# A change to a kernel

A Trainium2 kernel in Tile for eight cores. Each change is traced through the code before it is run; then its result is given, and at the end why.

## The inputs

From the reference program:

~~~python
D_MODEL = 4096
BATCH = 1
SEQ = 256
DEPTH = 1
HEAD_DIM = 128
N_HEADS = D_MODEL // HEAD_DIM
N_HEADS_A = N_HEADS // 2
N_HEADS_B = N_HEADS - N_HEADS_A
D_A = N_HEADS_A * HEAD_DIM
D_B = N_HEADS_B * HEAD_DIM
D_MIX = D_A + D_B
DILATED_PATTERNS = ((128, 1), (512, 4), (2048, 16))
Q_BLOCK = 128
NSA_KV_HEADS = 2
NSA_GROUP = N_HEADS_B // NSA_KV_HEADS
D_KV_B = NSA_KV_HEADS * HEAD_DIM
CMP_BLOCK = 32
CMP_STRIDE = 16
CMP_HIDDEN = 2 * HEAD_DIM
SLC_BLOCK = 64
SLC_TOP = 16
SLC_LOCAL = 2
WIN_B = 512
NORM_EPS = 1e-6
kernel_name = 'hybrid_dilated_nsa_block'
_drawn_inputs = setup_float32
def setup_float32(seed: int = 0) -> dict:
    key = jax.random.key(0)
    ks = jax.random.split(key, 14)
    d_in = sum(_in_widths())
    f = CMP_BLOCK * HEAD_DIM
    nrm = jax.random.normal
    return {
        'x': nrm(ks[0], (BATCH, SEQ, D_MODEL), jnp.float32),
        'norm_g': 1.0 + 0.02 * nrm(ks[1], (DEPTH, D_MODEL), jnp.float32),
        'w_in': nrm(ks[2], (DEPTH, D_MODEL, d_in), jnp.float32) * D_MODEL ** -0.5,
        'cmp_k_pe': 0.1 * nrm(ks[3], (DEPTH, CMP_BLOCK, HEAD_DIM), jnp.float32),
        'cmp_k_w1': nrm(ks[4], (DEPTH, f, CMP_HIDDEN), jnp.float32) * f ** -0.5,
        'cmp_k_w2': nrm(ks[5], (DEPTH, CMP_HIDDEN, HEAD_DIM), jnp.float32) * CMP_HIDDEN ** -0.5,
        'cmp_v_pe': 0.1 * nrm(ks[6], (DEPTH, CMP_BLOCK, HEAD_DIM), jnp.float32),
        'cmp_v_w1': nrm(ks[7], (DEPTH, f, CMP_HIDDEN), jnp.float32) * f ** -0.5,
        'cmp_v_w2': nrm(ks[8], (DEPTH, CMP_HIDDEN, HEAD_DIM), jnp.float32) * CMP_HIDDEN ** -0.5,
        'out_g_a': 1.0 + 0.02 * nrm(ks[9], (DEPTH, D_A), jnp.float32),
        'out_g_b': 1.0 + 0.02 * nrm(ks[10], (DEPTH, D_B), jnp.float32),
        'w_out': nrm(ks[11], (DEPTH, D_MIX, D_MODEL), jnp.float32) * D_MIX ** -0.5,
        'final_g': 1.0 + 0.02 * nrm(ks[12], (D_MODEL,), jnp.float32),
    }
def setup_float32(seed=0):
    import zlib
    import numpy as np
    out = dict(_drawn_inputs(seed))
    spreads = {}
    factors = {'norm_g': 3.205,
     'cmp_k_pe': 8.0,
     'out_g_a': 30.867,
     'out_g_b': 32.096,
     'final_g': 8.297,
     'cmp_v_pe': 5.465}
    for name, (base, spread) in spreads.items():
        noise = np.random.default_rng([zlib.crc32(name.encode()), seed]).standard_normal(out[name].shape)
        drawn = base * np.exp(spread * noise) if base else spread * noise
        out[name] = jnp.asarray(drawn.astype(out[name].dtype))
    for name, factor in factors.items():
        out[name] = (out[name] * factor).astype(out[name].dtype)
    return out
def setup_inputs():
    return {k: jnp.asarray(v).astype(jnp.bfloat16) for k, v in setup_float32(0).items()}
~~~

## The kernel

This version passes the check below.

~~~python
import math
import numpy as np
import concourse.bass as bass
from concourse import mybir
from concourse.libnrt import PhysicalAddress, get_dma_mask_from_physical, logical_to_physical_core_id
F32 = mybir.dt.float32
BF16 = mybir.dt.bfloat16
ALU = mybir.AluOpType
ACT = mybir.ActivationFunctionType
AX = mybir.AxisListType
ET = mybir.EngineType
NEG = -1.0e30
EPS = 1e-6
QA, KA, VA, ZA, QB, KV, ZB, GB = 0, 2048, 4096, 6144, 8192, 10240, 11776, 13824
CORES = ("core_a", "core_b", "hbm")
def input_shard_spec():
    return {
        "x": (None, None, CORES),
        "norm_g": (None, CORES),
        "cmp_k_pe": (None, CORES, None),
        "cmp_k_w1": (None, CORES, None),
        "cmp_v_pe": (None, CORES, None),
        "cmp_v_w1": (None, CORES, None),
        "out_g_a": (None, CORES),
        "out_g_b": (None, CORES),
        "w_out": (None, None, CORES),
        "final_g": (CORES,),
    }
def _slopes():
    sl = (2.0 ** (-8.0 * np.arange(1, 17) / 16)).astype(np.float32).reshape(8, 1, 2)
    return np.ascontiguousarray(np.broadcast_to(sl, (8, 128, 2)))
def kernel(tc, ins, outs):
    nc = tc.nc
    x, w_in, w_out, out = ins["x"], ins["w_in"], ins["w_out"], outs[0]
    sl_np = _slopes()
    sl_d = nc.inline_tensor(sl_np, name="slope_const")
    pe_, dve, act, pool, sp = nc.tensor, nc.vector, nc.scalar, nc.gpsimd, nc.sync
    groups = [list(range(8))]
    with (
        tc.sbuf_pool(name="sb", bufs=1) as sb,
        tc.sbuf_pool(name="wp", bufs=33) as wp,
        tc.sbuf_pool(name="tmp", bufs=3) as tp,
        tc.psum_pool(name="ps", bufs=8) as pp,
        tc.manual_schedule(),
    ):
        def bank(dt=F32):
            t = pp.tile([128, 512 if dt == F32 else 1024], dt, name="bank", tag="bank")
            return t
        xn = sb.tile([128, 2, 512], BF16, name="xn")
        ng = sb.tile([128, 4], BF16, name="ng")
        x_s = [sb.tile([128, 130 if p == 3 else 128], F32, name=f"x_s{p}") for p in range(4)]
        x_all = [sb.tile([128, 8, 130 if p == 3 else 128], F32, name=f"x_all{p}") for p in range(4)]
        idf = sb.tile([128, 128], F32, name="idf")
        idb = sb.tile([128, 128], BF16, name="idb")
        onesb = sb.tile([128, 128], BF16, name="onesb")
        rows = sb.tile([12, 128], BF16, name="rows")
        cols = sb.tile([128, 12], F32, name="cols")
        mA = sb.tile([128, 384], F32, name="mA")
        mC = sb.tile([128, 2, 15], F32, name="mC")
        cend = sb.tile([128, 2, 15], F32, name="cend")
        rvis = sb.tile([128, 2], F32, name="rvis")
        slp = sb.tile([128, 2], F32, name="slp")
        jrow = sb.tile([128, 384], F32, name="jrow")
        mB = sb.tile([128, 384], F32, name="mB")
        biasA = sb.tile([128, 2, 384], F32, name="biasA")
        biasB = sb.tile([128, 2, 384], F32, name="biasB")
        biasC = sb.tile([128, 2, 30], F32, name="biasC")
        warm = sb.tile([128, 512], BF16, name="warm")
        rr = sb.tile([128, 2], F32, name="rr")
        mhalf = sb.tile([128, 2], F32, name="mhalf")
        R = sb.tile([128, 256], F32, name="R")
        gates = sb.tile([128, 2, 6], F32, name="gates")
        w1 = sb.tile([128, 2, 4, 256], BF16, name="w1")
        w2 = sb.tile([128, 2, 2, 128], BF16, name="w2")
        gfin = sb.tile([128, 512], BF16, name="gfin")
        kv_s = sb.tile([128, 2, 192], BF16, name="kv_s")
        kv_all = sb.tile([128, 2, 1536], BF16, name="kv_all")
        kvg = sb.tile([128, 2, 4, 128], BF16, name="kvg")
        kwT = sb.tile([128, 2, 256], BF16, name="kwT")
        cT = sb.tile([128, 2, 2, 272], BF16, name="cT")
        rl = sb.tile([128, 2, 4, 30], BF16, name="rl")
        h_s = sb.tile([128, 120], F32, name="h_s")
        h_all = sb.tile([128, 8, 120], F32, name="h_all")
        kcmpT = sb.tile([128, 15], BF16, name="kcmpT")
        vcmp = sb.tile([128, 128], BF16, name="vcmp")
        qbT = sb.tile([128, 2, 256], BF16, name="qbT")
        qaT = sb.tile([128, 2, 256], BF16, name="qaT")
        kaT = sb.tile([128, 2, 256], BF16, name="kaT")
        va = sb.tile([128, 2, 256], BF16, name="va")
        I32 = mybir.dt.int32
        cntA, dist, dmod = biasA[:, 1, :], biasA[:, 0, :].bitcast(I32), biasB[:].bitcast(I32)
        oT = sb.tile([128, 4, 256], F32, name="oT")
        hitA = oT[:].rearrange("p a c -> p (a c)")[:, 0:384]
        y_s = [sb.tile([128, 130], F32, name=f"y_s{i}") for i in range(4)]
        y_all = [sb.tile([128, 8, 130], F32, name=f"y_all{i}") for i in range(4)]
        rab = sb.tile([128, 2, 2], F32, name="rab")
        tmpo = sb.tile([128, 2, 512], F32, name="tmpo")
        u_s = [sb.tile([128, 258], F32, name=f"u_s{i}") for i in range(2)]
        u_all = [sb.tile([128, 8, 258], F32, name=f"u_all{i}") for i in range(2)]
        shared = [t[:] for t in x_all] + [kv_all[:], h_all[:]] + [t[:] for t in y_all] + [t[:] for t in u_all]
        with tc.collective(replica_groups=groups, shared_outs=shared, sems=14) as cc:
            dve.memset(warm[:], 0.0)
            pool.memset(idf[:], 1.0)
            pool.affine_select(out=idf[:], in_=idf[:], pattern=[[-1, 128]], compare_op=ALU.is_equal,
                               fill=0.0, base=0, channel_multiplier=1)
            pool.tensor_copy(idb[:], idf[:])
            def after(inst, first, reason):
                tc.add_manual_dep(
                    inst.ins, first.ins.name,
                    mybir.DependencyInfo(mybir.DependencyClass.Sync, mybir.DependencyReason.DATA),
                    reason=reason)
            last = []
            DEPTH = 4
            def dma(out_ap, in_ap, paced=True):
                d = sp.dma_start(out=out_ap, in_=in_ap)
                if paced:
                    if len(last) >= DEPTH:
                        after(d, last[-DEPTH], "pace")
                    last.append(d)
                return d
            def kslice(t, i):
                return t.rearrange("(r q p) c -> q p r c", q=4, p=128)[i // 2, :, 4 * (i % 2):4 * (i % 2) + 4, :]
            def wtile():
                return wp.tile([128, 4, 262], BF16, name="wc", tag="wc")
            def wload(c0, i):
                t = wtile()
                dma(t[:, :, 0:256], kslice(w_in[0, :, bass.ds(c0, 256)], i))
                return t
            apid = act.partition_id()
            sp.dma_start(out=xn[:, :, 0:128], in_=x[0, :, 0:128].rearrange("(t p) c -> p t c", p=128))
            sp.dma_start(out=ng[:], in_=ins["norm_g"][0, :].rearrange("(k p) -> p k", p=128))
            sp.dma_start(out=xn[:, :, 128:512], in_=x[0, :, 128:512].rearrange("(t p) c -> p t c", p=128))
            pid = sp.partition_id()
            vpid = dve.partition_id()
            others = {ET.SP: sp.snap((pid + 7) >> 3)}
            vhalf = nc.s_assert_within(vpid >> 2, 0, 1, skip_runtime_bounds_check_because="core index is below 8")
            p256 = sp.snap(pid * 256)
            p192 = sp.snap(pid * 192 + KV)
            wA = [[wtile()], [], [], []]
            last.append(act.dma_start(out=wA[0][0][:, :, 0:256],
                                      in_=kslice(w_in[0, :, bass.ds(act.snap(apid * 192 + KV), 256)], 0)))
            act.dma_start(out=rows[0:2, :], in_=ins["out_g_a"][0, :].rearrange("(k p) -> k p", p=128))
            act.dma_start(out=rows[2:4, :], in_=ins["out_g_b"][0, :].rearrange("(k p) -> k p", p=128))
            act.dma_start(out=rows[4:8, :], in_=ins["cmp_k_pe"][0, :, :])
            act.dma_start(out=rows[8:12, :], in_=ins["cmp_v_pe"][0, :, :])
            wbank = bank()
            def warmup(n):
                for _ in range(n):
                    pe_.matmul(wbank[:], warm[:, 0:128], warm[:], start=True, stop=True)
            warmup(4)
            def xpiece(p):
                tx = bank(BF16)
                for tt in range(2):
                    pe_.transpose(tx[:, tt * 128:(tt + 1) * 128], xn[:, tt, p * 128:(p + 1) * 128], idb[:])
                return dve.tensor_tensor(out=x_s[p][:, 0:128].bitcast(BF16), in0=tx[:, 0:256],
                                         in1=ng[:, p:p + 1].to_broadcast([128, 256]), op=ALU.mult)
            ev0 = xpiece(0)
            warmup(1)
            for p in range(1, 4):
                xpiece(p)
            warmup(3)
            for tt in range(2):
                junk = tp.tile([128, 512], BF16, name="junk", tag="junk")
                act.activation(out=junk[:], in_=xn[:, tt, :], func=ACT.Square,
                               accum_out=x_s[3][:, 128 + tt:129 + tt])
            tpc = bank(BF16)
            def bcast(i, dst, src, pat, dep=None):
                inc = cc.remote_dma_broadcast_einops(dst, src, remote_sem=cc.sems[i], repeat=pat)
                if dep is not None:
                    after(cc.last_trigger, dep, "order on the DMA engines")
                cc.wait_inc(cc.sems[i], inc, acquire=[dst])
            for i in range(8):
                for a, c0 in enumerate((p192, p256 + QB, p256 + KA, p256 + QA)):
                    if i or a > 0:
                        wA[a].append(wload(c0, i))
                        if i == 0 and a == 2:
                            after(last[-1], ev0, "after the first piece")
                        if i == 4 and a == 1:
                            dma(slp[:], sl_d[bass.ds(pid, 1), :, :].rearrange("o p c -> p (o c)"), False)
            def consts_0():
                pool.memset(onesb[:], 1.0)
                pool.memset(mhalf[:], -0.5)
                pool.iota(jrow[:, 0:128], pattern=[[1, 128]], base=0, channel_multiplier=0,
                          allow_small_or_imprecise_dtypes=True)
                pool.iota(jrow[:, 128:384], pattern=[[1, 256]], base=0, channel_multiplier=0,
                          allow_small_or_imprecise_dtypes=True)
                pool.memset(mB[:], 0.0)
                pool.affine_select(out=mB[:, 0:128], in_=mB[:, 0:128], pattern=[[-1, 128]],
                                   compare_op=ALU.is_ge, fill=NEG, base=0, channel_multiplier=1)
                pool.affine_select(out=mB[:, 128:384], in_=mB[:, 128:384], pattern=[[-1, 256]],
                                   compare_op=ALU.is_ge, fill=NEG, base=128, channel_multiplier=1)
                pool.iota(dist[:, 0:128], pattern=[[-1, 128]], base=1024, channel_multiplier=1)
                pool.iota(dist[:, 128:384], pattern=[[-1, 256]], base=1024 + 128, channel_multiplier=1)
                pool.iota(cend[:], pattern=[[0, 2], [16, 15]], base=31, channel_multiplier=0,
                          allow_small_or_imprecise_dtypes=True)
                pool.memset(mC[:], 0.0)
                pool.affine_select(out=mC[:], in_=mC[:], pattern=[[128, 2], [-16, 15]], compare_op=ALU.is_ge, fill=NEG,
                                   base=-31, channel_multiplier=1)
                pool.memset(rvis[:], 1.0)
                pool.affine_select(out=rvis[:], in_=rvis[:], pattern=[[128, 2]], compare_op=ALU.is_ge, fill=0.0,
                                   base=-31, channel_multiplier=1)
            def xcast(p):
                bcast(p, x_all[p][:], x_s[p][:], "R p c -> S p R c", last_x[(0, 3, 11, 18)[p]] if p else None)
            last_x = list(last)
            xcast(0)
            consts_0()
            seqs = {"va": [], "zb": [], "za": []}
            g0 = sp.snap(pid * 6 + GB)
            for i in range(8):
                seqs["va"].append(wload(p256 + VA, i))
                dma(seqs["va"][i][:, :, 256:262], kslice(w_in[0, :, bass.ds(g0, 6)], i), False)
            dma(w2[:, 0], ins["cmp_k_w2"][0].rearrange("(i p) c -> p i c", p=128))
            dma(w1[:, 0], ins["cmp_k_w1"][0].rearrange("(i p) c -> p i c", p=128))
            dma(w1[:, 1], ins["cmp_v_w1"][0].rearrange("(i p) c -> p i c", p=128))
            for nm, off in (("za", ZA), ("zb", ZB)):
                for i in range(8):
                    seqs[nm].append(wload(p256 + off, i))
                    if nm == "za" and i == 3:
                        dma(w2[:, 1], ins["cmp_v_w2"][0].rearrange("(i p) c -> p i c", p=128))
            wo = []
            korder = [(br, h, r) for br in range(2) for h in range(2) for r in range(8)]
            for n in range(16):
                br, h, r = korder[2 * n]
                t = wtile()
                src = w_out[0, br * 2048:(br + 1) * 2048, :].rearrange("(r h p) c -> h p r c", h=2, p=128)
                dma(t[:].rearrange("p a b -> p (a b)")[:, 0:1024].rearrange("p (a b) -> p a b", a=2),
                    src[h, :, r:r + 2, :])
                wo.append(t)
                if n == 3:
                    dma(gfin[:], ins["final_g"][:].partition_broadcast(128))
            def xk(kt, lo=0, n=256):
                return x_all[kt // 8][:, kt % 8, lo // 2:(lo + n) // 2].bitcast(BF16)
            kvp, qbp, kap, qap = ([bank(), bank()] for _ in range(4))
            def rms_scale(dst, src, n):
                dve.tensor_scalar(out=dst, in0=src, scalar1=1.0 / n, scalar2=EPS, op0=ALU.mult, op1=ALU.add)
                pool.tensor_tensor(out=dst, in0=dst, in1=mhalf[:, 0:dst.shape[1]], op=ALU.pow)
            diag = sb.tile([128, 2, 2, 128], BF16, name="diag")
            rhl = sb.tile([128, 2, 2], F32, name="rhl")
            rhb = sb.tile([128, 2], BF16, name="rhb")
            SC = 128.0 ** -0.5
            for i in range(8):
                for j in range(4):
                    for tt in range(2):
                        pe_.matmul(kvp[tt][:, 0:192], xk(4 * i + j, tt * 128, 128), wA[0][i][:, j, 0:192],
                                   start=(4 * i + j == 0), stop=(4 * i + j == 31))
                if i == 0:
                    pe_.transpose(tpc[:, 0:12], rows[:], idb[0:12, 0:12])
                    dve.tensor_copy(cols[:], tpc[:, 0:12])
                    dve.tensor_scalar(out=cols[:, 0:4], in0=cols[:, 0:4], scalar1=0.5, scalar2=None, op0=ALU.mult)
                if i == 1:
                    dve.tensor_scalar(out=cntA, in0=dist, scalar1=1024.0 + 128.0, scalar2=None, op0=ALU.is_le)
                    for n, m in enumerate((3, 15)):
                        dve.tensor_scalar(out=dmod[:, n, :], in0=dist, scalar1=m, scalar2=None, op0=ALU.bitwise_and)
                        dve.tensor_scalar(out=hitA, in0=dmod[:, n, :], scalar1=0.0, scalar2=None, op0=ALU.is_equal)
                        dve.tensor_tensor(out=cntA, in0=cntA, in1=hitA, op=ALU.add)
                    dve.tensor_scalar(out=mA[:], in0=cntA, scalar1=0.5, scalar2=NEG, op0=ALU.is_lt, op1=ALU.mult)
                    dve.tensor_tensor(out=mA[:], in0=mA[:], in1=mB[:], op=ALU.add)
                    for edge, step in ((1.5, math.log(2.0)), (2.5, math.log(1.5))):
                        dve.tensor_scalar(out=hitA, in0=cntA, scalar1=edge, scalar2=step, op0=ALU.is_gt, op1=ALU.mult)
                        dve.tensor_tensor(out=mA[:], in0=mA[:], in1=hitA, op=ALU.add)
                for a, dst in ((1, qbp), (2, kap), (3, qap)):
                    if i == 7 and a == 3:
                        rp = bank()
                        for tt in range(2):
                            for p in range(2):
                                pe_.matmul(rp[:, tt * 128:(tt + 1) * 128], onesb[:], diag[:, p, tt, :],
                                           start=(p == 0), stop=(p == 1))
                    for j in range(4):
                        for h in range(2):
                            pe_.matmul(dst[h][:, 0:256], wA[a][i][:, j, h * 128:(h + 1) * 128], xk(4 * i + j),
                                       start=(4 * i + j == 0), stop=(4 * i + j == 31))
                    if i == 0 and a == 2:
                        for p in range(1, 4):
                            xcast(p)
                            if p == 1:
                                for t in u_all:
                                    pool.memset(t[:], 0.0)
                    if i == 6 and a == 1:
                        dve.tensor_reduce(out=rr[:], in_=x_all[3][:, :, 128:130].rearrange("p r t -> p t r"),
                                          axis=AX.X, op=ALU.add)
                        rms_scale(rr[:], rr[:], 4096.0)
                        dve.tensor_copy(rhb[:], rr[:])
                        dve.tensor_copy(rhl[:, 0, :], rhb[:])
                        dve.tensor_tensor(out=rhl[:, 1, :], in0=rr[:], in1=rhl[:, 0, :], op=ALU.subtract)
                        for p in range(2):
                            for tt in range(2):
                                dve.tensor_scalar(out=diag[:, p, tt, :], in0=idb[:], scalar1=rhl[:, p, tt:tt + 1],
                                                  scalar2=None, op0=ALU.mult)
                        for h in range(2):
                            dve.scalar_tensor_tensor(out=biasB[:, h, :], in0=jrow[:], scalar=slp[:, h:h + 1], in1=mB[:],
                                                     op0=ALU.mult, op1=ALU.add)
                            dve.scalar_tensor_tensor(out=biasA[:, h, :], in0=jrow[:], scalar=slp[:, h:h + 1], in1=mA[:],
                                                     op0=ALU.mult, op1=ALU.add)
                            dve.scalar_tensor_tensor(out=biasC[:, h, :], in0=cend[:].rearrange("p t c -> p (t c)"), scalar=slp[:, h:h + 1],
                                                 in1=mC[:].rearrange("p t c -> p (t c)"), op0=ALU.mult, op1=ALU.add)
                    if i == 7 and a == 1:
                        for tt in range(2):
                            act.activation(out=kv_s[:, tt, :], in_=kvp[tt][:, 0:192], func=ACT.Copy,
                                           scale=rr[:, tt:tt + 1])
                        bcast(4, kv_all[:].rearrange("p a (r c) -> p a r c", r=8), kv_s[:], "R p a c -> S p a R c")
            dve.tensor_copy(R[:], rp[:, 0:256])
            for h in range(2):
                for dst, src, sc in ((qaT, qap, SC), (kaT, kap, 1.0)):
                    dve.scalar_tensor_tensor(out=dst[:, h, :], in0=src[h][:, 0:256], scalar=sc, in1=R[:],
                                             op0=ALU.mult, op1=ALU.mult)
            for h in range(2):
                dve.scalar_tensor_tensor(out=qbT[:, h, :], in0=qbp[h][:, 0:256], scalar=SC, in1=R[:],
                                         op0=ALU.mult, op1=ALU.mult)
            def wst(nm, h, half, box):
                if half == 0:
                    box[h] = bank()
                for kt in range(16 * half, 16 * half + 16):
                    pe_.matmul(box[h][:, 0:256], seqs[nm][kt // 4][:, kt % 4, h * 128:(h + 1) * 128],
                               xk(kt), start=(kt == 0), stop=(kt == 31))
            def nat_k(nm, j, box):
                for tt in range(2) if j == 0 else ():
                    box[tt] = bank()
                for kt in range(8 * j, 8 * j + 8):
                    for tt in range(2):
                        pe_.matmul(box[tt][:, 0:262], xk(kt, tt * 128, 128), seqs[nm][kt // 4][:, kt % 4, :],
                                   start=(kt == 0), stop=(kt == 31))
            def wst_k(nm, j, box):
                for h in range(2) if j == 0 else ():
                    box[h] = bank()
                for kt in range(8 * j, 8 * j + 8):
                    for h in range(2):
                        pe_.matmul(box[h][:, 0:256], seqs[nm][kt // 4][:, kt % 4, h * 128:(h + 1) * 128],
                                   xk(kt), start=(kt == 0), stop=(kt == 31))
            def s_stage(qT, kT):
                ps = bank()
                pe_.matmul(ps[:, 0:128], qT[:, 0:128], kT[:, 0:128], start=True, stop=True)
                pe_.matmul(ps[:, 128:384], qT[:, 128:256], kT, start=True, stop=True)
                return ps
            def m_stage(ps, bias):
                m = tp.tile([128, 8], F32, name="mm", tag="mm", bufs=7)
                e = tp.tile([128, 384], BF16, name="ee", tag="ee", bufs=6)
                for i, (lo, hi) in enumerate(((0, 128), (128, 384))):
                    t = tp.tile([128, 256], F32, name="sc", tag="sc", bufs=4)
                    dve.tensor_tensor_reduce(out=t[:, 0:hi - lo], in0=ps[:, lo:hi], in1=bias[:, lo:hi], scale=-1.0,
                                             scalar=3.0e38, op0=ALU.add, op1=ALU.min, accum_out=m[:, i:i + 1])
                    act.activation(out=e[:, lo:hi], in_=t[:, 0:hi - lo], func=ACT.Exp, bias=m[:, i:i + 1], scale=-1.0,
                                   accum_out=m[:, 2 + i:3 + i])
                return e, m
            def g_stage(em, gate):
                e, m = em
                p = tp.tile([128, 384], BF16, name="pt", tag="pt", bufs=6)
                dve.reciprocal(out=m[:, 4:6], in_=m[:, 2:4])
                for i, (lo, hi) in enumerate(((0, 128), (128, 384))):
                    if gate is None:
                        dve.tensor_scalar(out=p[:, lo:hi], in0=e[:, lo:hi], scalar1=m[:, 4 + i:5 + i], scalar2=None,
                                          op0=ALU.mult)
                    else:
                        dve.tensor_scalar(out=p[:, lo:hi], in0=e[:, lo:hi], scalar1=m[:, 4 + i:5 + i], scalar2=gate(i),
                                          op0=ALU.mult, op1=ALU.mult)
                return p
            def t_stage(p):
                t = bank(BF16)
                for i in range(3):
                    dst = (0, 1, 2)[i]
                    pe_.transpose(t[:, dst * 128:(dst + 1) * 128], p[:, i * 128:(i + 1) * 128], idb[:])
                pT = tp.tile([128, 384], BF16, name="pT", tag="pT", bufs=6)
                act.activation(out=pT[:], in_=t[:, 0:384], func=ACT.Copy)
                return pT
            def pv_stage(po, pT, v0, v1, first, lastp):
                pe_.matmul(po[:, 0:256], v0, pT[:, 0:256], start=first, stop=False, skip_group_check=True)
                pe_.matmul(po[:, 128:256], v1, pT[:, 256:384], start=False, stop=lastp, skip_group_check=True)
            vab, zab, zbb = {}, {}, {}
            gr = sb.tile([128, 2, 6], F32, name="gr")
            def evac_v(tt):
                act.activation(out=va[:, tt, :], in_=vab[tt][:, 0:256], func=ACT.Copy, scale=rr[:, tt:tt + 1])
                dve.tensor_scalar(out=gr[:, tt, :], in0=vab[tt][:, 256:262], scalar1=rr[:, tt:tt + 1],
                                  scalar2=None, op0=ALU.mult)
            def finish_o(idx, po):
                dve.tensor_copy(oT[:, idx, :], po[:, 0:256])
                sq = tp.tile([128, 256], BF16, name="sq", tag="sq", bufs=2)
                act.activation(out=sq[:], in_=po[:, 0:256], func=ACT.Square)
                return sq
            def ss_stage(idx, sq):
                s = bank()
                for tt in range(2):
                    pe_.matmul(s[:, tt:tt + 1], sq[:, tt * 128:(tt + 1) * 128], onesb[:, 0:1], start=True, stop=True)
                dve.tensor_copy(y_s[idx][:, 128:130], s[:, 0:2])
            def z_fin(idx, box, h):
                gcol = cols[:, idx:idx + 1]
                zs = tp.tile([128, 256], F32, name="zs", tag="zs", bufs=2)
                dve.tensor_tensor(out=zs[:], in0=box[h][:, 0:256], in1=R[:], op=ALU.mult)
                th = tp.tile([128, 256], F32, name="th", tag="th", bufs=2)
                act.activation(out=th[:], in_=zs[:], func=ACT.Tanh, scale=0.5)
                dve.scalar_tensor_tensor(out=th[:], in0=th[:], scalar=1.0, in1=zs[:], op0=ALU.add, op1=ALU.mult)
                dve.scalar_tensor_tensor(out=y_s[idx][:, 0:128].bitcast(BF16), in0=oT[:, idx, :], scalar=gcol, in1=th[:],
                                         op0=ALU.mult, op1=ALU.mult)
                bcast(6 + idx, y_all[idx][:], y_s[idx][:], "R p c -> S p R c")
            def pv_b(psT, pwT, pcT):
                po = bank()
                pv_stage(po, psT, kvg[:, 0, 1, :], kvg[:, 1, 1, :], True, False)
                pv_stage(po, pwT, kvg[:, 0, 3, :], kvg[:, 1, 3, :], False, False)
                pe_.matmul(po[:, 0:256], vcmp[0:15, :], pcT[0:15, :], start=False, stop=True, skip_group_check=True)
                return po
            def c_stage():
                ps = bank()
                for h in range(2):
                    for tt in range(2):
                        pe_.matmul(ps[:, (2 * h + tt) * 15:(2 * h + tt) * 15 + 15], qbT[:, h, tt * 128:(tt + 1) * 128],
                                   kcmpT[:], start=True, stop=True)
                t = sb.tile([128, 4, 15], F32, name="tc")
                mc = sb.tile([128, 3, 4], F32, name="mc")
                ec = sb.tile([128, 4, 15], F32, name="ec")
                pc = sb.tile([128, 4, 15], BF16, name="pc")
                dve.tensor_tensor(out=t[:].rearrange("p a c -> p (a c)"), in0=ps[:, 0:60],
                                  in1=biasC[:].rearrange("p h c -> p (h c)"), op=ALU.add)
                dve.tensor_reduce(out=mc[:, 0, :], in_=t[:], axis=AX.X, op=ALU.max)
                dve.tensor_tensor(out=t[:], in0=t[:], in1=mc[:, 0, :].unsqueeze(2).to_broadcast([128, 4, 15]),
                                  op=ALU.subtract)
                act.activation(out=ec[:], in_=t[:], func=ACT.Exp)
                dve.tensor_reduce(out=mc[:, 1, :], in_=ec[:], axis=AX.X, op=ALU.add)
                dve.reciprocal(out=mc[:, 2, :], in_=mc[:, 1, :])
                dve.tensor_tensor(out=mc[:, 2, :].rearrange("p (h t) -> p h t", h=2),
                                  in0=mc[:, 2, :].rearrange("p (h t) -> p h t", h=2),
                                  in1=gates[:].rearrange("p t (h b) -> p h t b", h=2)[:, :, :, 0], op=ALU.mult)
                dve.tensor_tensor(out=pc[:], in0=ec[:], in1=mc[:, 2, :].unsqueeze(2).to_broadcast([128, 4, 15]),
                                  op=ALU.mult)
                return pc
            def ct_stage(pc):
                t = bank(BF16)
                for i in range(4):
                    pe_.transpose(t[0:15, i * 128:(i + 1) * 128], pc[:, i, :], idb[:])
                pcT = sb.tile([128, 512], BF16, name="pcT")
                act.activation(out=pcT[0:15, :], in_=t[0:15, 0:512], func=ACT.Copy)
                return pcT
            gate = lambda h, b: (lambda tt: gates[:, tt, h * 3 + b:h * 3 + b + 1])
            nat_k("va", 0, vab)
            tk = bank(BF16)
            tkv = tk[:].rearrange("p (a t) -> p a t", a=4)
            for kvi in range(2):
                for g in range(2):
                    for tt in range(2):
                        c0 = kvi * 256 + g * 128
                        pe_.transpose(tkv[:, kvi * 2 + g, tt * 128:(tt + 1) * 128], kv_all[:, tt, c0:c0 + 128], idb[:])
            dve.tensor_copy(cT[:, 0, :, 0:256], tkv[:, 0:2, :])
            act.activation(out=cT[:, 1, :, 0:256], in_=tkv[:, 2:4, :], func=ACT.Copy)
            vgrp = dve.snap(vhalf * 128)
            kvv = kv_all[:].rearrange("p t (i c) -> p t i c", c=256)
            for tt in range(2):
                dve.tensor_copy(kvg[:, tt], kvv[:, tt, 2:6, bass.ds(vgrp, 128)])
            vl = dve.snap(vpid * 4)
            for kvi in range(2):
                dve.tensor_tensor(out=rl[:, kvi].rearrange("p i (g c) -> p g i c", g=2),
                                  in0=cT[:, kvi, :, bass.ds(vl, 240)].rearrange("p g (c s) -> p g s c", s=16)[:, :, 0:4, :],
                                  in1=cols[:, 4 + kvi * 4:8 + kvi * 4].unsqueeze(1).unsqueeze(3).to_broadcast([128, 2, 4, 15]),
                                  op=ALU.add)
            sa0 = s_stage(qaT[:, 0, :], kaT[:, 0, :])
            ea0 = m_stage(sa0, biasA[:, 0])
            nat_k("va", 1, vab)
            sa1 = s_stage(qaT[:, 1, :], kaT[:, 1, :])
            ea1 = m_stage(sa1, biasA[:, 1])
            pa0 = g_stage(ea0, None)
            tk2 = bank(BF16)
            for a, c in ((0, 0), (1, 2)):
                for tt in range(2):
                    pe_.transpose(tk2[:, a * 256 + tt * 128:a * 256 + (tt + 1) * 128], kvg[:, tt, c, :], idb[:])
            act.activation(out=kwT[:].rearrange("p a t -> p (a t)"), in_=tk2[:, 0:512], func=ACT.Copy)
            nat_k("va", 2, vab)
            ss0 = s_stage(qbT[:, 0, :], kwT[:, 0, :])
            es0 = m_stage(ss0, biasB[:, 0])
            pa1 = g_stage(ea1, None)
            pa0T = t_stage(pa0)
            nat_k("va", 3, vab)
            hp = bank()
            for kvi in range(2):
                for half in range(2):
                    o0 = (kvi * 2 + half) * 30
                    for i in range(4):
                        pe_.matmul(hp[:, o0:o0 + 30], w1[:, kvi, i, half * 128:(half + 1) * 128], rl[:, kvi, i, :],
                                   start=(i == 0), stop=(i == 3))
            dve.tensor_copy(h_s[:], hp[:, 0:120])
            bcast(5, h_all[:], h_s[:], "R p c -> S p R c")
            evac_v(0)
            evac_v(1)
            act.activation(out=gates[:], in_=gr[:], func=ACT.Tanh, scale=0.5)
            sw0 = s_stage(qbT[:, 0, :], kwT[:, 1, :])
            ew0 = m_stage(sw0, biasB[:, 0])
            dve.tensor_scalar(out=gates[:], in0=gates[:], scalar1=0.5, scalar2=0.5, op0=ALU.mult, op1=ALU.add)
            g0v = gates[:].rearrange("p t (h b) -> p t h b", h=2)[:, :, :, 0]
            dve.tensor_tensor(out=g0v, in0=g0v, in1=rvis[:].unsqueeze(2).to_broadcast([128, 2, 2]), op=ALU.mult)
            pa1T = t_stage(pa1)
            ps0 = g_stage(es0, gate(0, 1))
            wst_k("za", 0, zab)
            po = bank()
            pv_stage(po, pa0T, va[:, 0, 0:128], va[:, 1, 0:128], True, True)
            sqa0 = finish_o(0, po)
            ss1 = s_stage(qbT[:, 1, :], kwT[:, 0, :])
            es1 = m_stage(ss1, biasB[:, 1])
            pw0 = g_stage(ew0, gate(0, 2))
            ps0T = t_stage(ps0)
            wst_k("za", 1, zab)
            po = bank()
            pv_stage(po, pa1T, va[:, 0, 128:256], va[:, 1, 128:256], True, True)
            sqa1 = finish_o(1, po)
            hh = sb.tile([128, 4, 15], F32, name="hh")
            vg15 = dve.snap(vhalf * 15)
            dve.tensor_reduce(out=hh[:], in_=h_all[:].rearrange("p r (a c) -> p a c r", a=4)[:, :, bass.ds(vg15, 15), :],
                              axis=AX.X, op=ALU.add)
            h2 = sb.tile([128, 4, 15], F32, name="h2")
            hg = sb.tile([128, 4, 15], BF16, name="hg")
            dve.tensor_tensor(out=h2[:], in0=hh[:], in1=hh[:], op=ALU.mult)
            dve.tensor_scalar(out=h2[:], in0=h2[:], scalar1=0.044715, scalar2=1.0, op0=ALU.mult, op1=ALU.add)
            dve.tensor_tensor(out=h2[:], in0=h2[:], in1=hh[:], op=ALU.mult)
            act.activation(out=h2[:], in_=h2[:], func=ACT.Tanh, scale=0.7978845608028654)
            dve.scalar_tensor_tensor(out=hg[:], in0=h2[:], scalar=1.0, in1=hh[:], op0=ALU.add, op1=ALU.mult)
            sw1 = s_stage(qbT[:, 1, :], kwT[:, 1, :])
            ew1 = m_stage(sw1, biasB[:, 1])
            ps1 = g_stage(es1, gate(1, 1))
            ss_stage(0, sqa0)
            pw0T = t_stage(pw0)
            wst_k("za", 2, zab)
            pw1 = g_stage(ew1, gate(1, 2))
            cp = bank()
            for half in range(2):
                pe_.matmul(cp[:, 0:15], w2[:, 0, half, :], hg[:, half, :], start=(half == 0), stop=(half == 1))
            for half in range(2):
                pe_.matmul(cp[0:15, 128:256], hg[:, 2 + half, :], w2[:, 1, half, :], start=(half == 0), stop=(half == 1))
            dve.tensor_scalar(out=kcmpT[:], in0=cp[:, 0:15], scalar1=0.5, scalar2=None, op0=ALU.mult)
            dve.tensor_scalar(out=vcmp[0:15, :], in0=cp[0:15, 128:256], scalar1=0.5, scalar2=None, op0=ALU.mult)
            ss_stage(1, sqa1)
            wst_k("za", 3, zab)
            ps1T = t_stage(ps1)
            pc = c_stage()
            pw1T = t_stage(pw1)
            z_fin(0, zab, 0)
            z_fin(1, zab, 1)
            wst("zb", 0, 0, zbb)
            pcT = ct_stage(pc)
            wst("zb", 0, 1, zbb)
            sqb0 = finish_o(2, pv_b(ps0T, pw0T, pcT[:, 0:256]))
            sqb1 = finish_o(3, pv_b(ps1T, pw1T, pcT[:, 256:512]))
            wst("zb", 1, 0, zbb)
            ss_stage(2, sqb0)
            z_fin(2, zbb, 0)
            ss_stage(3, sqb1)
            wst("zb", 1, 1, zbb)
            z_fin(3, zbb, 1)
            def branch_scale(br):
                s4 = tp.tile([128, 2, 2], F32, name="s4", tag="s4", bufs=2)
                for h in range(2):
                    v = y_all[br * 2 + h][:, :, 128:130]
                    dve.tensor_reduce(out=s4[:, h, :], in_=v.rearrange("p r t -> p t r"), axis=AX.X, op=ALU.add)
                dve.tensor_tensor(out=rab[:, br, :], in0=s4[:, 0, :], in1=s4[:, 1, :], op=ALU.add)
                rms_scale(rab[:, br, :], rab[:, br, :], 2048.0)
            def oproj(br, outs_, hs=(0, 1)):
                for h in hs:
                    for r in range(8):
                        n = (br * 2 + h) * 8 + r
                        wt = wo[n // 2][:].rearrange("p a b -> p (a b)")[:, (n % 2) * 512:(n % 2) * 512 + 512]
                        for tt, dst, lo, hi in outs_:
                            pe_.matmul(dst[:, 0:hi - lo], y_all[br * 2 + h][:, r, tt * 64:(tt + 1) * 64].bitcast(BF16),
                                       wt[:, lo:hi], start=(h == 0 and r == 0), stop=(h == 1 and r == 7))
            cuts = ((0, 0, 256), (0, 256, 512), (1, 0, 320), (1, 320, 512))
            def span(i):
                tt, lo, hi = cuts[i]
                return tt, lo, hi, (slice(0, 1 + hi // 2) if lo == 0 else slice(1 + lo // 2, 258)), (0 if lo == 0 else 257)
            def to_rank0(items):
                for arm in tc.SwitchCoreId([ET.Pool]):
                    rank = arm.logical % 8
                    root = PhysicalAddress.from_phys(
                        logical_to_physical_core_id(arm.logical - rank, arm.node_id_4), node_id=arm.node_id_4)
                    for i in items:
                        tt, lo, hi, sl, c = span(i)
                        cc.remote_dma(u_all[tt][:, rank, sl], u_s[tt][:, sl], remote_sem=cc.sems[10 + i], pid=root.pnc,
                                      routing_id=root.rid,
                                      dma_engine_mask=get_dma_mask_from_physical(arm.pa.phys, root.phys))
                    if rank == 0:
                        for i in items:
                            tt, lo, hi, sl, c = span(i)
                            inc = 0
                            for k in range(8):
                                peer = logical_to_physical_core_id(arm.logical + k, arm.node_id_4)
                                inc += bin(get_dma_mask_from_physical(peer, root.phys)).count("1")
                            cc.wait_inc(cc.sems[10 + i], inc, acquire=[u_all[tt][:, :, sl]])
            us = {}
            def mix(i):
                tt, lo, hi, sl, c = span(i)
                n = hi - lo
                u = us[i] = tp.tile([128, 512], F32, name="u", tag="u", bufs=2)
                dve.scalar_tensor_tensor(out=u[:, 0:n], in0=accb[i][:, 0:n], scalar=rab[:, 1, tt:tt + 1],
                                         in1=tmpo[:, tt, lo:hi], op0=ALU.mult, op1=ALU.add)
            def square(i):
                tt, lo, hi, sl, c = span(i)
                n = hi - lo
                junk = tp.tile([128, 512], BF16, name="junk", tag="junk")
                act.activation(out=junk[:, 0:n], in_=us[i][:, 0:n], func=ACT.Square, accum_out=u_s[tt][:, c:c + 1])
            def gain(i):
                tt, lo, hi, sl, c = span(i)
                dve.tensor_tensor(out=u_s[tt][:, 1 + lo // 2:1 + hi // 2].bitcast(BF16), in0=us[i][:, 0:hi - lo],
                                  in1=gfin[:, lo:hi], op=ALU.mult)
            def tail1(i):
                mix(i)
                square(i)
                gain(i)
            epst = sb.tile([128, 1], F32, name="epst")
            rt = sb.tile([128, 2, 4], F32, name="rt")
            def ss_sum(dst, tt, c):
                dve.tensor_reduce(out=dst, in_=u_all[tt][:, :, c:c + 1].rearrange("p r t -> p t r"), axis=AX.X, op=ALU.add)
            def pre(tt):
                ss_sum(rt[:, tt, 0:1], tt, 0)
                dve.tensor_scalar(out=rt[:, tt, 0:1], in0=rt[:, tt, 0:1], scalar1=1.0 / 4096.0, scalar2=EPS,
                                  op0=ALU.mult, op1=ALU.add)
            def root(tt):
                ss_sum(rt[:, tt, 1:2], tt, 257)
                act.activation(out=rt[:, tt, 2:3], in_=rt[:, tt, 1:2], func=ACT.Sqrt, scale=1.0 / 4096.0,
                               bias=rt[:, tt, 0:1])
            def recip(tt):
                dve.reciprocal(out=rt[:, tt, 3:4], in_=rt[:, tt, 2:3])
            def put(tt, r0, n=2, on_act=False):
                v = u_all[tt][:, r0:r0 + n, 1:257].bitcast(BF16)
                if on_act:
                    act.activation(out=v, in_=v, func=ACT.Copy, scale=rt[:, tt, 3:4])
                else:
                    dve.tensor_scalar(out=v, in0=v, scalar1=rt[:, tt, 3:4], scalar2=None, op0=ALU.mult)
                stores.append((out[0, tt * 128:(tt + 1) * 128, :].rearrange("p (r c) -> p r c", r=8)[:, r0:r0 + n, :], v))
            stores = []
            acca = [bank(), bank()]
            accb = [bank() for _ in range(4)]
            def part(i):
                tt, lo, hi = cuts[i]
                oproj(1, ((tt, accb[i], lo, hi),))
            def plus_x(tt):
                dve.scalar_tensor_tensor(out=tmpo[:, tt, :], in0=acca[tt][:], scalar=rab[:, 0, tt:tt + 1],
                                         in1=xn[:, tt, :], op0=ALU.mult, op1=ALU.add)
            oproj(0, ((0, acca[0], 0, 512), (1, acca[1], 0, 512)))
            branch_scale(0)
            plus_x(0)
            dve.memset(epst[:], EPS)
            act.activation(out=rt[:, 0, 0:1], in_=epst[:], func=ACT.Sqrt)
            branch_scale(1)
            plus_x(1)
            part(0)
            tail1(0)
            part(1)
            tail1(1)
            to_rank0((0, 1))
            pre(0)
            part(2)
            mix(2)
            root(0)
            square(2)
            gain(2)
            recip(0)
            put(0, 0, 1)
            put(0, 1, 1, on_act=True)
            part(3)
            tail1(3)
            to_rank0((2, 3))
            put(0, 2)
            put(0, 4, on_act=True)
            put(0, 6)
            pre(1)
            root(1)
            recip(1)
            put(1, 0, 1)
            put(1, 1, 2)
            put(1, 6, on_act=True)
            put(1, 3, 3)
            for arm in tc.Switch(others, 2):
                if arm == 0:
                    for dst, src in stores:
                        sp.dma_start(out=dst, in_=src)
~~~

## The check

Each version is built for the chip and then run in the instruction-level simulator with its race detector on. The run must end, and the outputs must be finite and agree with the reference within bounds. A version can fail by a data race, a semaphore race, a deadlock, NaN or inf, wrong values, a read of memory that it has not written, or a refusal by the build. The simulator fills memory that was never written with NaN and refuses most reads of bytes that still belong to an earlier tile. Tile gives a tile its slot at its first write; tiles of one tag take their slots in the order in which the code first writes them, while other ready work may be reordered; a deadlock over slots is found when the kernel is built. The race detector takes semaphore waits and drains, with what follows from them, as order. Queue order serves between TensorE's matmuls and transposes, except in the row-tile case below; on another engine it does not order a compute instruction's write after an earlier compute instruction's read, whatever the distance. It also counts as data races, when nothing orders them, two engines on one PSUM bank and 32-partition quadrant, reads included; two matmuls from different row tiles of one tiling mode into one bank and quadrant; and two Pool instructions in which different Q7 cores both read or both write the same 16 partitions, the cores being counted from each operand's start partition. A wait on an engine's compute instruction covers its earlier compute instructions. Most reads of SBUF or PSUM bytes last written under another tensor's name are refused, padding included.

## Change 1, to the kernel above

~~~diff
--- before.py
+++ after.py
@@ -126,9 +126,10 @@
                 t = wtile()
                 dma(t[:, :, 0:256], kslice(w_in[0, :, bass.ds(c0, 256)], i))
                 return t
+            gcol = ins["norm_g"][0, :].rearrange("(k p) -> p k", p=128)
+            act.dma_start(out=ng[:, 0:1], in_=gcol[:, 0:1])
             apid = act.partition_id()
             sp.dma_start(out=xn[:, :, 0:128], in_=x[0, :, 0:128].rearrange("(t p) c -> p t c", p=128))
-            sp.dma_start(out=ng[:], in_=ins["norm_g"][0, :].rearrange("(k p) -> p k", p=128))
             sp.dma_start(out=xn[:, :, 128:512], in_=x[0, :, 128:512].rearrange("(t p) c -> p t c", p=128))
             pid = sp.partition_id()
             vpid = dve.partition_id()
@@ -143,6 +144,10 @@
             act.dma_start(out=rows[2:4, :], in_=ins["out_g_b"][0, :].rearrange("(k p) -> k p", p=128))
             act.dma_start(out=rows[4:8, :], in_=ins["cmp_k_pe"][0, :, :])
             act.dma_start(out=rows[8:12, :], in_=ins["cmp_v_pe"][0, :, :])
+            qb0 = wtile()
+            qsrc = kslice(w_in[0, :, bass.ds(p256 + QB, 256)], 0)
+            dma(qb0[:, 0:2, 0:256], qsrc[:, 0:2, :], False)
+            sp.dma_start(out=ng[:, 1:4], in_=gcol[:, 1:4])
             wbank = bank()
             def warmup(n):
                 for _ in range(n):
@@ -172,9 +177,12 @@
             for i in range(8):
                 for a, c0 in enumerate((p192, p256 + QB, p256 + KA, p256 + QA)):
                     if i or a > 0:
-                        wA[a].append(wload(c0, i))
-                        if i == 0 and a == 2:
+                        if i == 0 and a == 1:
+                            dma(qb0[:, 2:4, 0:256], qsrc[:, 2:4, :])
                             after(last[-1], ev0, "after the first piece")
+                            wA[a].append(qb0)
+                        else:
+                            wA[a].append(wload(c0, i))
                         if i == 4 and a == 1:
                             dma(slp[:], sl_d[bass.ds(pid, 1), :, :].rearrange("o p c -> p (o c)"), False)
             def consts_0():
@@ -620,9 +628,9 @@
             stores = []
             acca = [bank(), bank()]
             accb = [bank() for _ in range(4)]
-            def part(i):
+            def part(i, hs=(0, 1)):
                 tt, lo, hi = cuts[i]
-                oproj(1, ((tt, accb[i], lo, hi),))
+                oproj(1, ((tt, accb[i], lo, hi),), hs)
             def plus_x(tt):
                 dve.scalar_tensor_tensor(out=tmpo[:, tt, :], in0=acca[tt][:], scalar=rab[:, 0, tt:tt + 1],
                                          in1=xn[:, tt, :], op0=ALU.mult, op1=ALU.add)
@@ -633,9 +641,11 @@
             act.activation(out=rt[:, 0, 0:1], in_=epst[:], func=ACT.Sqrt)
             branch_scale(1)
             plus_x(1)
-            part(0)
+            part(0, (0,))
+            part(1, (0,))
+            part(0, (1,))
             tail1(0)
-            part(1)
+            part(1, (1,))
             tail1(1)
             to_rank0((0, 1))
             pre(0)
~~~

### Trace

1. The hunks in order.
 - Hunk 1: new view `gcol`, shape [128, 4]. `ng[:, 0:1]` is now loaded from the ACT queue, ahead of `act.partition_id()`, and the whole-`ng` load on SP is removed.
 - Hunk 2: `qb0 = wtile()` (tag "wc", 33 slots), view `qsrc`, an unpaced SP load of `qb0[:, 0:2, 0:256]`, then an SP load of `ng[:, 1:4]`.
 - Hunk 3: for i=0, a=1 only the second half of `qb0` is loaded, paced, with the `ev0` dependency. That dependency used to sit on the i=0, a=2 load.
 - Hunk 4: `part` gains `hs` and passes it to `oproj`.
 - Hunk 5: the branch-1 halves run as (0,h0), (1,h0), (0,h1), tail1(0), (1,h1), tail1(1), touching `accb[0]` and `accb[1]`.

2. `ng`: does every column have a writer before its read? The readers are the `xpiece` lines, `in1=ng[:, p:p + 1]`. For p=0 the column comes from `act.dma_start(out=ng[:, 0:1], in_=gcol[:, 0:1])`. For p=1, 2, 3 it comes from `sp.dma_start(out=ng[:, 1:4], in_=gcol[:, 1:4])`. Both stand before `ev0 = xpiece(0)` in the code and write the tile under its own name, so Tile puts the DMA waits on the DVE reads. The ranges 0:1 and 1:4 together cover all four columns.

3. Do the two `ng` loads race, being on two queues? Byte ranges per partition are 0–1 and 2–7, disjoint. `ev0` reads bytes 0–1 and shares none with the SP load. Shapes agree: the core's norm_g is 512 values, `gcol` is [128, 4], its slices are [128, 1] and [128, 3], matching the destinations in bf16. The copy neither casts nor transposes, so the Trainium skill's DMA rules permit it from ACT or SP.

4. Name check: does `gcol` collide? `z_fin` assigns its own `gcol = cols[:, idx:idx + 1]`, a function-local name. The outer one is used only in the two loads.

5. `qb0` slot order. First writes of tag "wc": `wA[0][0]` by ACT, then `qb0` by its first-half load, then i=0 a=2, a=3, i=1 a=0 and so on. Before the change the second tile was the i=0 a=1 `wload`, the same place. Tile count stays 32+8+8+8+16 = 72 over 33 slots, so slot 34 onward recycles tiles in the same sequence. A second write to a tile that already has its slot claims nothing.

6. `qb0` contents. `qsrc` is [128, 4, 256]; `qsrc[:, 0:2, :]` goes to rows 0:2 and `qsrc[:, 2:4, :]` to rows 2:4. Matmuls at i=0, a=1 read `wA[1][0][:, j, h*128:...]`, j=0..3, columns below 256. `wA[a].append(qb0)` with a=1 puts it at index 0, and i=1 appends index 1, so i stays aligned through i=7. The address uses `p256 + QB`, snapped on SP, and both loads issue on SP. The unpaced first half is absent from `last`, but the matmul's read of rows 0:2 still depends on its own DMA, so pacing carries no correctness here.

7. `last` indices. Trips: `last[0]` ACT load, `last[1]` `qb0` second half, `last[2]` i=0 a=2, `last[3]` i=0 a=3. At i=1, a=0 the length is 4 and the wait is on `last[0]`. Next, i=1 a=1 waits on `last[1]`. The final load, i=7 a=3, is `last[31]`. `last_x[(0, 3, 11, 18)[p]]` therefore names the same weight loads as before. The `after(last[-1], ev0, ...)` line follows the paced `dma`, so `last[-1]` is the half load and not the ACT one.

8. Can the earlier `ev0` wait stop SP for ever? SP now stalls before the second half of `qb0`. `ev0` needs `xn[:, :, 0:128]` (SP, issued earlier), `ng[:, 0:1]` (ACT, no wait on SP), `idb` from Pool, and two PE transposes behind `warmup(4)`, which needs only the DVE memset. `xn[:, :, 128:512]` and `ng[:, 1:4]` also precede the stall on SP. Nothing `ev0` needs sits behind it, so there is no cycle. The a=2 load loses its explicit wait, but that wait protected no bytes: its tile is a fresh slot, and its reason string concerns timing.

9. Broadcast order: `xcast(0)` sends `x_s[0]` and waits on its DVE write through Tile. `cc.sems[0..3]` increments and waits are unedited, and the removed `ng` load carried no semaphore of `cc`.

10. Split accumulation. `part(0, (0,))` calls `oproj(1, ((0, accb[0], 0, 256),), (0,))`: r=0 has start true, r=7 has stop false because h is 0. `part(1, (0,))` does likewise into `accb[1]` with columns 256:512. `part(0, (1,))` has h=1: start never true, stop true at r=7. Each bank gets 16 matmuls, n=16..23 and then 24..31, one start and one stop.

11. Does the start on `accb[1]` clear the open group on `accb[0]`? The Trainium skill's PSUM page says `first_mm` clears only the 2 KiB bank holding the output, on the quadrants written. Each `bank()` is 512 fp32 = 2 KiB, so the two tiles are two live banks and the sums of `accb[0]` keep their bits.

12. Bank slots. First writes near the end: zbb[0], ct, po, po, zbb[1], ss2, ss3, acca0, acca1, accb0, accb1, accb2, accb3. `accb1` is still first written after `accb0` and before `accb2`. It needs a bank released by finished work such as the first `po`, whose readers in `finish_o` stand earlier and do not depend on `accb`. Eight slots suffice without a wait on `tail1(0)`.

13. PSUM conflict: `mix(0)` reads `accb[0]` while PE runs `part(1, (1,))` into `accb[1]`, another bank. The DVE read waits for the last `accb[0]` matmul, which TensorE completes in program order. Weights in `wo[8..15]` have no later claimant for their slots; `y_all[2]` and `y_all[3]` are acquired through `cc.wait_inc` in `bcast`.

14. Tail order: `tail1(0)`, `tail1(1)`, `to_rank0((0, 1))` keep their sequence, so `u` and `junk` tiles rotate as before, and `u_s[0]` is complete before the sends.

15. Weighing: no fault stands. The riskiest new access is the interleaved open group in `accb[0]` and `accb[1]`; `accb = [bank() for _ in range(4)]`, one bank per group, closes it. Next is the earlier `ev0` wait, closed by the order of the SP loads ahead of it. The forecast is that the version passes.

Verdict before the run: it passes the check (chance of passing: 92 in 100).

### Result

The version passed the check.

## Why change 1 passed

A near version read memory that it had not written, or went out of bounds:

~~~text
concourse.bass_interp.WorkerFailure: Worker process crashed during simulation: 1 (exit code 1), 2 (exit code 1), 3 (exit code 1), 4 (exit code 1), 5 (exit code 1), 6 (exit code 1), 7 (exit code 1), 8 (exit code 1)
Worker 1 raised RuntimeError: Attempt to read data for sbuf tensor ng_109 (id: 7) accessed memory that's uninitialized
(The other workers' errors are in this exception's `raised`, and on stderr.)
~~~

From that version to this one:

~~~diff
--- before.py
+++ after.py
@@ -145,4 +145,8 @@
             act.dma_start(out=rows[4:8, :], in_=ins["cmp_k_pe"][0, :, :])
             act.dma_start(out=rows[8:12, :], in_=ins["cmp_v_pe"][0, :, :])
+            qb0 = wtile()
+            qsrc = kslice(w_in[0, :, bass.ds(p256 + QB, 256)], 0)
+            dma(qb0[:, 0:2, 0:256], qsrc[:, 0:2, :], False)
+            sp.dma_start(out=ng[:, 1:4], in_=gcol[:, 1:4])
             wbank = bank()
             def warmup(n):
@@ -175,11 +179,7 @@
                     if i or a > 0:
                         if i == 0 and a == 1:
-                            t = wtile()
-                            src = kslice(w_in[0, :, bass.ds(c0, 256)], 0)
-                            dma(t[:, 0:2, 0:256], src[:, 0:2, :], False)
-                            sp.dma_start(out=ng[:, 1:4], in_=gcol[:, 1:4])
-                            dma(t[:, 2:4, 0:256], src[:, 2:4, :])
+                            dma(qb0[:, 2:4, 0:256], qsrc[:, 2:4, :])
                             after(last[-1], ev0, "after the first piece")
-                            wA[a].append(t)
+                            wA[a].append(qb0)
                         else:
                             wA[a].append(wload(c0, i))
~~~

The easiest place to break was the split load of `ng`. DVE reads column p in `xpiece` through `in1=ng[:, p:p + 1]`, and `ev0 = xpiece(0)` and the loop `for p in range(1, 4)` with `xpiece(p)` are written before the weight loop. Columns 1 to 3 have one writer, `sp.dma_start(out=ng[:, 1:4], in_=gcol[:, 1:4])`. In this version that line precedes every `xpiece`, so Tile records a read after a write and makes DVE wait for the DMA. Column 0 is covered the same way by the ACT load `act.dma_start(out=ng[:, 0:1], in_=gcol[:, 0:1])`.

The near version had the 1:4 load inside the weight loop, in the branch `if i == 0 and a == 1:`, after all four `xpiece` calls in code order. The later write could then only be ordered behind the reads. The message, a read of uninitialised memory in tensor `ng_109`, fits: likely the read of column 1 in `xpiece(1)`, since the message names neither columns nor instruction.

The deciding rule comes from the code and Tile's tracking of dependencies in program order: a read waits only for writes written before it. The move of the `qb0` half-load with it is harmless, as both halves are written before the matmuls read `wA[1][0]`.

On a chip. No chip run of this version is shown, and a pass in the simulator leaves that open.

The trace in hindsight. The forecast was right. Step 2 decided it: it finds a writer for each `ng` column, "Both stand before `ev0 = xpiece(0)` in the code". That is exactly what the near version lacked. In step 5 "slot 34 onward" should read tile 34 onward, since `wp` has 33 slots. Recounted: 32+8+8+8+16 = 72 tiles, `last[31]` as the i=7 a=3 load, n = 16..23 and 24..31, `wo[8..15]`, and `accb[1]` eight bank tiles after the first listed `po`. The pass settles, in the simulator, the doubts over the earlier `ev0` wait, the slot order of `qb0`, and the open groups in `accb[0]` and `accb[1]`. Step 15 ranks the open groups as riskiest, while the near run shows the `ng` order to be the place that broke.

To carry over. When a load is split into column pieces or moved later in a Tile kernel, check for each piece that its write stands in the code before the first read of those columns; a load written after the read cannot feed it.
